# Final-norm output tail: ordering of the PSUM reads by the Scalar and Vector engines, with the matching semaphore counts

A Trainium2 kernel in raw Bass, reviewed for correctness before it was run.

## The reference

~~~python
import jax, jax.numpy as jnp
from jax import lax
import numpy as np
D_MODEL = 2048
BATCH = 1
SEQ = 256
DEPTH = 1
DEC_BATCH = 8
DEC_SEQ = 4
PAST_LEN = 1024
PAGE_SIZE = 128
MLSTM_HEADS = 8
MLSTM_DH = 128
MLSTM_W = MLSTM_HEADS * MLSTM_DH
MLSTM_CHUNK = 64
MOBA_HEADS = 8
MOBA_DH = 128
MOBA_W = MOBA_HEADS * MOBA_DH
MOBA_BLOCK = 256
MOBA_TOPK = 3
MOBA_QCHUNK = 32
N_MEM = 256
XATTN_HEADS = 4
XATTN_DH = 128
XATTN_W = XATTN_HEADS * XATTN_DH
D_FF = -(-8 * D_MODEL // (3 * 256)) * 256
NORM_EPS = 1e-6
IN_SPLITS = (MLSTM_W, MLSTM_W, MLSTM_W, MLSTM_W, 2 * MLSTM_HEADS, MOBA_W, MOBA_W, MOBA_W, D_MODEL, D_MODEL)
IN_WIDTH = sum(IN_SPLITS)
IN_OFFSETS = tuple(sum(IN_SPLITS[:i + 1]) for i in range(len(IN_SPLITS) - 1))
kernel_name = 'hybrid_mlstm_moba_xattn_decode_step'
def rms_norm(x, g):
    xf = x.astype(jnp.float32)
    y = xf * lax.rsqrt(jnp.mean(xf * xf, axis=-1, keepdims=True) + NORM_EPS)
    return (y * g.astype(jnp.float32)).astype(x.dtype)
def alibi_slopes(n):
    return jnp.exp2(-8.0 * jnp.arange(1, n + 1, dtype=jnp.float32) / n)
def mlstm_chunkwise(q, k, v, ig, lf, C0, n0, m0):
    B, T, H, DH = q.shape
    L = MLSTM_CHUNK if T % MLSTM_CHUNK == 0 else T
    nc = T // L
    def chunks(a):
        return jnp.moveaxis(a.reshape((B, nc, L) + a.shape[2:]), 1, 0)
    causal = jnp.tril(jnp.ones((L, L), dtype=bool))[None, :, :, None]
    def step(carry, xs):
        C, n, m = carry
        qc, kc, vc, igc, lfc = xs
        b = jnp.cumsum(lfc, axis=1)
        logw = jnp.where(causal, b[:, :, None, :] - b[:, None, :, :] + igc[:, None, :, :], -jnp.inf)
        log_prev = b + m[:, None, :]
        m_t = jnp.maximum(log_prev, jnp.max(logw, axis=2))
        w = jnp.exp(logw - m_t[:, :, None, :])
        w_prev = jnp.exp(log_prev - m_t)
        s = jnp.einsum('bjhd,bshd->bjsh', qc, kc) * w
        num = jnp.einsum('bjsh,bshe->bjhe', s, vc) + w_prev[..., None] * jnp.einsum('bjhd,bhde->bjhe', qc, C)
        den = jnp.sum(s, axis=2) + w_prev * jnp.einsum('bjhd,bhd->bjh', qc, n)
        h = num / jnp.maximum(jnp.abs(den), jnp.exp(-m_t))[..., None]
        m_end = m_t[:, -1]
        w_end = jnp.exp(b[:, -1:] - b + igc - m_end[:, None])
        decay = jnp.exp(b[:, -1] + m - m_end)
        C = decay[..., None, None] * C + jnp.einsum('bsh,bshd,bshe->bhde', w_end, kc, vc)
        n = decay[..., None] * n + jnp.einsum('bsh,bshd->bhd', w_end, kc)
        return (C, n, m_end), h
    (C, n, m), hs = lax.scan(step, (C0, n0, m0), (chunks(q), chunks(k), chunks(v), chunks(ig), chunks(lf)))
    return jnp.moveaxis(hs, 0, 1).reshape(B, T, H, DH), C, n, m
def moba_attention(q, pos, k_all, v_all):
    B, T, H, DH = q.shape
    NB = k_all.shape[1] // MOBA_BLOCK
    kb = k_all.reshape(B, NB, MOBA_BLOCK, H, DH)
    vb = v_all.reshape(B, NB, MOBA_BLOCK, H, DH)
    kbar = jnp.mean(kb, axis=2, dtype=jnp.float32)
    topk = min(MOBA_TOPK, NB)
    slopes = alibi_slopes(H)
    qb = MOBA_QCHUNK if T % MOBA_QCHUNK == 0 else T
    nq = T // qb
    q_chunks = jnp.moveaxis(q.reshape(B, nq, qb, H, DH), 1, 0)
    pos_chunks = pos.reshape(nq, qb)
    b_idx = jnp.arange(B)[:, None, None, None]
    h_idx = jnp.arange(H)[None, None, :, None]
    blk_ids = jnp.arange(NB)
    offs = jnp.arange(MOBA_BLOCK)
    def attend(args):
        qq, pp = args
        own = pp // MOBA_BLOCK
        gate = jnp.einsum('bthd,bnhd->bthn', qq.astype(jnp.float32), kbar)
        past_blk = (blk_ids[None, :] < own[:, None])[None, :, None, :]
        gate = jnp.where(past_blk, gate, -jnp.inf)
        _, top = lax.top_k(gate, topk)
        own_b = jnp.broadcast_to(own[None, :, None, None], (B, qb, H, 1)).astype(top.dtype)
        sel = jnp.concatenate([top, own_b], axis=-1)
        blk_ok = jnp.concatenate([top < own_b, jnp.ones_like(own_b, dtype=bool)], axis=-1)
        kg = kb[b_idx, sel, :, h_idx]
        vg = vb[b_idx, sel, :, h_idx]
        dist = pp[None, :, None, None, None] - (sel[..., None] * MOBA_BLOCK + offs)
        ok = blk_ok[..., None] & (dist >= 0)
        s = (jnp.einsum('bthd,bthnkd->bthnk', qq, kg).astype(jnp.float32)
             - slopes[None, None, :, None, None] * dist.astype(jnp.float32))
        s = jnp.where(ok, s, -jnp.inf)
        p = jax.nn.softmax(s.reshape(B, qb, H, -1), axis=-1).reshape(s.shape)
        return jnp.einsum('bthnk,bthnkd->bthd', p.astype(vg.dtype), vg).astype(q.dtype)
    out = lax.map(attend, (q_chunks, pos_chunks))
    return jnp.moveaxis(out, 0, 1).reshape(B, T, H, DH)
def memory_kv(mem, norm_mem, w_xk, w_xv):
    B, M, _ = mem.shape
    mn = rms_norm(mem, norm_mem)
    return ((mn @ w_xk).reshape(B, M, XATTN_HEADS, XATTN_DH),
            (mn @ w_xv).reshape(B, M, XATTN_HEADS, XATTN_DH))
def cross_attend(xn, mem_k, mem_v, w_xq, w_xo):
    B, T, _ = xn.shape
    q = (xn @ w_xq).reshape(B, T, XATTN_HEADS, XATTN_DH) * (XATTN_DH ** -0.5)
    s = jnp.einsum('bthd,bmhd->bhtm', q, mem_k).astype(jnp.float32)
    p = jax.nn.softmax(s, axis=-1).astype(mem_v.dtype)
    o = jnp.einsum('bhtm,bmhd->bthd', p, mem_v).reshape(B, T, XATTN_W).astype(xn.dtype)
    return o @ w_xo
def decoder_layer(x, pos, C0, n0, m0, past_k, past_v, mem_k, mem_v, W):
    B, T, _ = x.shape
    f32 = jnp.float32
    xn = rms_norm(x, W['norm_mix'])
    q_m, k_m, v_m, o_m, if_pre, q_a, k_a, v_a, g_m, g_a = jnp.split(xn @ W['w_in'], IN_OFFSETS, axis=-1)
    gates = if_pre.astype(f32) + W['b_if'].astype(f32)
    ig = gates[..., :MLSTM_HEADS]
    lf = jax.nn.log_sigmoid(gates[..., MLSTM_HEADS:])
    hm = lambda a: a.reshape(B, T, MLSTM_HEADS, MLSTM_DH).astype(f32)
    h_m, C, n, m = mlstm_chunkwise(hm(q_m), hm(k_m) * (MLSTM_DH ** -0.5), hm(v_m), ig, lf,
                                   C0.astype(f32), n0.astype(f32), m0.astype(f32))
    h_m = (h_m * lax.rsqrt(jnp.mean(h_m * h_m, axis=-1, keepdims=True) + NORM_EPS)
           * W['mh_gain'].astype(f32).reshape(MLSTM_HEADS, MLSTM_DH))
    h_m = (h_m.reshape(B, T, MLSTM_W) * jax.nn.sigmoid(o_m.astype(f32))).astype(x.dtype)
    ha = lambda a: a.reshape(B, T, MOBA_HEADS, MOBA_DH)
    k_a, v_a = ha(k_a), ha(v_a)
    if past_k is None:
        k_all, v_all = k_a, v_a
    else:
        k_all = jnp.concatenate([past_k, k_a.astype(past_k.dtype)], axis=1)
        v_all = jnp.concatenate([past_v, v_a.astype(past_v.dtype)], axis=1)
    pad = (-k_all.shape[1]) % MOBA_BLOCK
    if pad:
        k_all = jnp.pad(k_all, ((0, 0), (0, pad), (0, 0), (0, 0)))
        v_all = jnp.pad(v_all, ((0, 0), (0, pad), (0, 0), (0, 0)))
    h_a = moba_attention(ha(q_a) * (MOBA_DH ** -0.5), pos, k_all, v_all).reshape(B, T, MOBA_W)
    u = jax.nn.sigmoid(g_m) * (h_m @ W['w_proj_m']) + jax.nn.sigmoid(g_a) * (h_a @ W['w_proj_a'])
    x = x + u @ W['w_out']
    x = x + cross_attend(rms_norm(x, W['norm_xattn']), mem_k, mem_v, W['w_xq'], W['w_xo'])
    xf = rms_norm(x, W['norm_ffn'])
    x = x + (jax.nn.silu(xf @ W['w_ffn_gate']) * (xf @ W['w_ffn_up'])) @ W['w_ffn_down']
    return x, k_a, v_a, C, n, m
def setup_inputs(seed: int = 0) -> dict:
    key = jax.random.key(seed)
    ks = iter(jax.random.split(key, 48))
    n_pages = PAST_LEN // PAGE_SIZE
    n_used = DEC_BATCH * n_pages
    n_phys = n_used + max(1, n_used // 4)
    D, L = D_MODEL, DEPTH
    def nrm(shape, scale=1.0):
        return scale * jax.random.normal(next(ks), shape, jnp.float32)
    def gain(n):
        return 1.0 + nrm((L, n), 0.01)
    page_table = jax.random.permutation(next(ks), n_phys)[:n_used].reshape(DEC_BATCH, n_pages).astype(jnp.int32)
    b_if = jnp.concatenate([nrm((L, MLSTM_HEADS), 0.1),
                            jnp.linspace(3.0, 6.0, MLSTM_HEADS, dtype=jnp.float32)[None] + nrm((L, MLSTM_HEADS), 0.1)], axis=-1)
    return {
        'x_prompt': nrm((BATCH, SEQ, D)),
        'x_sample': nrm((DEC_BATCH, DEC_SEQ, D)),
        'cache_k': nrm((L, n_phys, PAGE_SIZE, MOBA_HEADS, MOBA_DH)),
        'cache_v': nrm((L, n_phys, PAGE_SIZE, MOBA_HEADS, MOBA_DH)),
        'cache_mem_k': nrm((L, DEC_BATCH, N_MEM, XATTN_HEADS, XATTN_DH)),
        'cache_mem_v': nrm((L, DEC_BATCH, N_MEM, XATTN_HEADS, XATTN_DH)),
        'state_C': nrm((L, DEC_BATCH, MLSTM_HEADS, MLSTM_DH, MLSTM_DH), 0.5),
        'state_n': 0.5 * jnp.abs(nrm((L, DEC_BATCH, MLSTM_HEADS, MLSTM_DH))),
        'state_m': nrm((L, DEC_BATCH, MLSTM_HEADS)),
        'page_table': page_table,
        'mem_prompt': nrm((BATCH, N_MEM, D)),
        'norm_mix': gain(D),
        'w_in': nrm((L, D, IN_WIDTH), D ** -0.5),
        'b_if': b_if,
        'mh_gain': gain(MLSTM_W),
        'w_proj_m': nrm((L, MLSTM_W, D), MLSTM_W ** -0.5),
        'w_proj_a': nrm((L, MOBA_W, D), MOBA_W ** -0.5),
        'w_out': nrm((L, D, D), D ** -0.5),
        'norm_xattn': gain(D),
        'norm_mem': gain(D),
        'w_xq': nrm((L, D, XATTN_W), D ** -0.5),
        'w_xk': nrm((L, D, XATTN_W), D ** -0.5),
        'w_xv': nrm((L, D, XATTN_W), D ** -0.5),
        'w_xo': nrm((L, XATTN_W, D), XATTN_W ** -0.5),
        'norm_ffn': gain(D),
        'w_ffn_gate': nrm((L, D, D_FF), D ** -0.5),
        'w_ffn_up': nrm((L, D, D_FF), D ** -0.5),
        'w_ffn_down': nrm((L, D_FF, D), D_FF ** -0.5),
        'norm_final': 1.0 + nrm((D,), 0.01),
    }
def reference(x_prompt, x_sample, cache_k, cache_v, cache_mem_k, cache_mem_v, state_C, state_n, state_m,
              page_table, mem_prompt, norm_mix, w_in, b_if, mh_gain, w_proj_m, w_proj_a, w_out,
              norm_xattn, norm_mem, w_xq, w_xk, w_xv, w_xo, norm_ffn, w_ffn_gate, w_ffn_up, w_ffn_down,
              norm_final):
    B, T, _ = x_prompt.shape
    DB, TS, _ = x_sample.shape
    past = page_table.shape[1] * cache_k.shape[2]
    pos_p = jnp.arange(T, dtype=jnp.int32)
    pos_s = past + jnp.arange(TS, dtype=jnp.int32)
    hp, hs = x_prompt, x_sample
    kp_l, vp_l, Cp_l, np_l, mp_l, mkp_l, mvp_l = [], [], [], [], [], [], []
    ks_l, vs_l, Cs_l, ns_l, ms_l = [], [], [], [], []
    for l in range(DEPTH):
        W = dict(norm_mix=norm_mix[l], w_in=w_in[l], b_if=b_if[l], mh_gain=mh_gain[l],
                 w_proj_m=w_proj_m[l], w_proj_a=w_proj_a[l], w_out=w_out[l],
                 norm_xattn=norm_xattn[l], w_xq=w_xq[l], w_xo=w_xo[l],
                 norm_ffn=norm_ffn[l], w_ffn_gate=w_ffn_gate[l], w_ffn_up=w_ffn_up[l],
                 w_ffn_down=w_ffn_down[l])
        mk_p, mv_p = memory_kv(mem_prompt, norm_mem[l], w_xk[l], w_xv[l])
        C0 = jnp.zeros((B, MLSTM_HEADS, MLSTM_DH, MLSTM_DH), jnp.float32)
        n0 = jnp.zeros((B, MLSTM_HEADS, MLSTM_DH), jnp.float32)
        m0 = jnp.zeros((B, MLSTM_HEADS), jnp.float32)
        hp, kp, vp, Cp, n_p, mp = decoder_layer(hp, pos_p, C0, n0, m0, None, None, mk_p, mv_p, W)
        past_k = cache_k[l][page_table].reshape(DB, past, MOBA_HEADS, MOBA_DH)
        past_v = cache_v[l][page_table].reshape(DB, past, MOBA_HEADS, MOBA_DH)
        hs, k_s, v_s, Cs, n_s, ms = decoder_layer(hs, pos_s, state_C[l], state_n[l], state_m[l],
                                                  past_k, past_v, cache_mem_k[l], cache_mem_v[l], W)
        kp_l.append(kp); vp_l.append(vp); Cp_l.append(Cp); np_l.append(n_p); mp_l.append(mp)
        mkp_l.append(mk_p); mvp_l.append(mv_p)
        ks_l.append(k_s); vs_l.append(v_s); Cs_l.append(Cs); ns_l.append(n_s); ms_l.append(ms)
    y_prompt = rms_norm(hp, norm_final)
    y_sample = rms_norm(hs, norm_final)
    k_prompt = jnp.stack(kp_l)
    v_prompt = jnp.stack(vp_l)
    C_prompt = jnp.stack(Cp_l).astype(state_C.dtype)
    n_prompt = jnp.stack(np_l).astype(state_n.dtype)
    m_prompt = jnp.stack(mp_l).astype(state_m.dtype)
    mem_k_prompt = jnp.stack(mkp_l)
    mem_v_prompt = jnp.stack(mvp_l)
    k_sample = jnp.stack(ks_l).astype(cache_k.dtype)
    v_sample = jnp.stack(vs_l).astype(cache_v.dtype)
    C_sample = jnp.stack(Cs_l).astype(state_C.dtype)
    n_sample = jnp.stack(ns_l).astype(state_n.dtype)
    m_sample = jnp.stack(ms_l).astype(state_m.dtype)
    return (y_prompt, y_sample, k_prompt, v_prompt, C_prompt, n_prompt, m_prompt, mem_k_prompt, mem_v_prompt,
            k_sample, v_sample, C_sample, n_sample, m_sample)
_drawn_inputs = setup_inputs
def setup_inputs(seed=0):
    import zlib
    import numpy as np
    out = dict(_drawn_inputs(seed))
    spreads = {}
    factors = {'norm_mix': 3.188,
     'mh_gain': 8.0,
     'norm_xattn': 8.0,
     'norm_mem': 5.703,
     'norm_ffn': 7.738,
     'norm_final': 5.702}
    for name, (base, spread) in spreads.items():
        noise = np.random.default_rng([zlib.crc32(name.encode()), seed]).standard_normal(out[name].shape)
        drawn = base * np.exp(spread * noise) if base else spread * noise
        out[name] = __import__('jax').numpy.asarray(drawn.astype(out[name].dtype))
    for name, factor in factors.items():
        out[name] = (out[name] * factor).astype(out[name].dtype)
    return out
~~~

## The kernel before

This version failed with a data race:

~~~text
PsumBankConflict: PSUM bank conflict (core 0): Activation READ(bank2) and the earlier DVE READ(bank2) both use PSUM bank 2, partitions 0-31, and nothing orders them: the earlier instruction is DVE instruction #1443 and engine Activation is only synchronized with DVE instructions through #1442. Two engines may not access one 2048-byte PSUM bank within the same 32-partition quadrant at the same time, reads included and whether or not their bytes overlap (here partitions 0-127 on DVE and 0-127 on Activation): the bank is one single-ported RAM per partition and the hardware does not arbitrate. On trn2 the NEFF runs to completion and NRT reports TRAINIUM_NC_ERROR_TYPE_PSUM_COLLISION (NRT_EXEC_COMPLETED_WITH_ERR, code 1004), a colliding read can return corrupted data and a colliding Activation or DVE write is mostly dropped; measured for every pairing of a PE write, an Activation read or write and a DVE read or write in one block, clean across quadrants and across banks. Order the two with a semaphore wait, or put them on different banks. (neuron-cc's scheduler fences such pairs, in a pass concourse does not run; Tile serializes the accesses to each PSUM bank.)
Prior Instruction I-4156 : DVE TensorTensor wait:S[y_tile_transposed]>=7 out=[dt.float32@y_tok_186_set+1536:[[6144, 128], [1, 256]]] in=[dt.float32@bank2_set:[[512, 128], [1, 256]], dt.float32@y_gain_187_set+1536:[[2048, 128], [1, 256]]] op=AluOpType.mult 
[cut]
~~~

Parts that the change does not touch are left out, as marked.

~~~python
import numpy as np
import concourse.bass as bass
from concourse import mybir
from contextlib import ExitStack
F32 = mybir.dt.float32
F32R = mybir.dt.float32r
I32 = mybir.dt.int32
ACT = mybir.ActivationFunctionType
ALU = mybir.AluOpType
AX = mybir.AxisListType.X
ds = bass.ds
P = 128
D = 2048
KT = D // P
TP, NB, TS = 256, 8, 4
NS = NB * TS
NT = TP + NS
H, DH = 8, 128
XH = 4
FF = 5632
PAGES, PAST = 8, 1024
BLOCKS = 4
MEM = 256
FH = FF // P // 2
FU = FH // 2
OWN = NS - TS
NEG = -1e30
EPS = 1e-6
SCALE = float(DH) ** -0.5
W_IF = 4 * H * DH
W_QA = W_IF + 2 * H
W_GM = W_QA + 3 * H * DH
W_GA = W_GM + D
SLOTS = 3
UNIT = KT * 256
CONST = dict(ident=128, cadd=384, cdist=384, sadd=32, tri=128, tris=32, lastp=128, lasts=32,
             bmask=8, lastm=8, slopes=8, rank=4)
CW = sum(CONST.values())
# ... lines 39 to 70 left out
class Phase:
# ... lines 72 to 100 left out
    def evacs(self, i, t):
        return i * (self.tiles // 2) + (self.tile0 + t) // 2
def wait(eng, sem, value):
    if not (isinstance(value, int) and value <= 0):
        eng.wait_ge(sem, value)
# ... lines 106 to 125 left out
def build(nc, a, o):
    N_PHYS = a["cache_k"].shape[1]
# ... lines 128 to 149 left out
    with ctx:
# ... lines 151 to 160 left out
        def sem(name):
            return ctx.enter_context(nc.semaphore(name))
# ... lines 163 to 174 left out
        K = {}
# ... lines 176 to 232 left out
        DP = put("d_P", [NS, PAST + NS])
        PT = put("d_PT", [P, PAGES + 1, NS])
# ... lines 235 to 237 left out
        U = put("x_u", [P, KT, NT])
# ... lines 239 to 269 left out
        top[0] = xn_at
        yout, gbc = put("y_tok", [P, 3, D]), put("y_gain", [P, D])
        ytile = put("y_tile", [P, 2, NT])
        yss, yms, yr, yu = put("y_ss", [P, 3, 8]), put("y_ms", [P, 3]), put("y_r", [P, 3]), put("y_u", [P, 3])
        assert top[0] <= xn_end
        B = [ctx.enter_context(nc.psum_tensor(f"bank{b}", [P, 512], F32)) for b in range(8)]
        G = B[0:2]
        PARAMS = 16 * 13
        ML_DVE, MO_DVE = 38, 7
# ... lines 279 to 312 left out
        f_a, f_hi, f_lo = sems("f_", "a_ready hi lo")
        y_gain, y_x, y_t, y_ev, y_sq, y_ms, y_ln, y_r, y_dve, y_act, y_out = sems("y_",
            "gain_in tile_ready tile_transposed tile_copied tile_squared ms_ready ln_ready r_ready rows_by_dve rows_by_act stored")
        block = ctx.enter_context(nc.Block())
# ... lines 317 to 328 left out
        def _(sp):
# ... lines 330 to 419 left out
            for t, q, ready, at_least in ((0, 0, y_dve, 1), (1, 0, y_act, 1), (0, 1, y_dve, 2), (1, 1, y_act, 2),
# ... lines 421 to 423 left out
                dst = yp[t] if t < 2 else o["y_sample"].rearrange("b t d -> (b t) d")
                sp.dma_start(dst[:, cols], yout[0:(P, P, NS)[t], t, cols]).then_inc(y_out, 16)
            sp.wait_ge(y_out, 96)
        @block.gpsimd
        def _(gp):
# ... lines 429 to 474 left out
            gp.wait_ge(gemm_done, p_dn[1].conv(0, 0))
            gp.dma_start(gbc[:], a["norm_final"].partition_broadcast(P)).then_inc(y_gain, 16)
            gp.wait_ge(c_out, 64)
            gp.wait_ge(m_c0s, 128)
# ... lines 479 to 483 left out
        def _(act):
            ac = Chain(act, ach)
            def hi(ph, i, u, c, src):
                act.wait_ge(landed[ph.slot(u)], ph.landed(i, u))
                wait(act, gemm_done, ph.conv(i, c - 1))
                nc.scalar.activation(like(wh[ph.half(c)], src), src, ACT.Copy).then_inc(hi_ready, 1)
            def norm(q, src, n):
                sq, _, nms, nr, nu = later_scratch if q else first_scratch
                for k in range(0, KT, 2):
                    wait(act, sq_used, KT * q + k - 3)
                    nc.scalar.activation(sq[:, k % 4, 0:n], src[:, k, :], ACT.Square).then_inc(sq_ready, 1)
                act.wait_ge(ms_ready, q + 1)
# ... lines 496 to 627 left out
            def mo_body(i, gemm, attn):
                for j in range(6):
# ... lines 630 to 642 left out
                    if gemm and j == 5:
                        wait(act, a_vs, 48 * i)
                        wait(act, a_vcp, i)
                        tok_copy(a_vtr, i + 1, (B[4], B[5]), vst, a_vc)
            mo_body(0, True, False)
# ... lines 648 to 718 left out
                    norm_hi(1, MEM, j - 1, mxh)
            mem_hi(0)
            norm_hi(1, MEM, 3, mxh)
            mem_hi(1)
            for j in range(2, 8):
                mem_hi(j)
                mem_evac(j - 2)
                if j == 4:
                    act.wait_ge(evac_done[0], p_mem.evacs(0, (0 + p_mem.tile0) % 2))
                    act.wait_ge(evac_done[1], p_mem.evacs(0, (1 + p_mem.tile0) % 2))
                    norm(2, xT, NT)
                if j > 4:
                    norm_hi(2, NT, j - 5, xh)
            xq_hi(0)
            mem_evac(6)
            norm_hi(2, NT, 3, xh)
            xq_hi(1)
            mem_evac(7)
            for n in range(4):
                act.wait_ge(c_kvt, n + 1)
                a_copy((mVt, mKt)[n // 2][:, n % 2, :], B[2 + n][:]).then_inc(c_kvc, 1)
            for j in range(2, 6):
                if j < 4:
                    xq_hi(j)
                t = j - 2
                act.wait_ge(gemm_done, p_xq.conv(0, t + 1))
                nc.scalar.activation(xq[:, t, :], G[p_xq.bank(t)][:, 0:NT], ACT.Copy, scale=SCALE).then_inc(evac_done[p_xq.bank(t)], 1)
            act.wait_ge(c_step, c_x)
            for h in range(XH):
                for r in range(2):
                    last = nc.scalar.activation(xP[:, h, r, :], xP[:, h, r, :], ACT.Exp, bias=xmx[:, h, r:r + 1], accum_out=xsm[:, h, r:r + 1])
            last.then_inc(c_step, 1)
            k_copies(xKT, d_tr, d_ss, d_kta, 128, 0, 0, a_copy)
            act.wait_ge(c_step, c_ptr)
            for h in range(XH):
                last = a_copy(xPT[:, h, :], B[2 + h][:])
            last.then_inc(c_step, 1)
            act.wait_ge(c_sstep, c_sx)
            for u in range(2):
                last = nc.scalar.activation(xDP[:, u, :], xDP[:, u, :], ACT.Exp, bias=smx[:, u:u + 1], accum_out=ssm[:, u:u + 1])
            last.then_inc(c_sstep, 1)
            act.wait_ge(c_sstep, c_spt)
            a_copy(xPTs[:], B[2][:].rearrange("p (m c) -> p m c", c=P)).then_inc(c_sstep, 1)
            act.wait_ge(c_ctx, 3)
            a_copy(ctxh[:], octx[:]).then_inc(c_chi, 1)
            for j in range(4):
                hi(p_xo, 0, j // 2, j, xo_src(j))
            act.wait_ge(c_xo, 4)
            act.wait_ge(c_out, 64)
            hi(p_up[0], 0, 0, 0, src256(p_up[0].slot(0), 0))
            norm(3, xT, NT)
            for g_ in range(4):
                norm_hi(3, NT, g_, xh)
            def up_evac(f, i, t):
                ph = p_up[f]
                act.wait_ge(gemm_done, ph.conv(i, t + 1))
                a_copy(fg[:, t, :], G[ph.bank(t)][:, 0:NT])
                nc.scalar.activation(fe[:, t, :], G[ph.bank(t)][:, 0:NT], ACT.Exp, scale=-1.0).then_inc(evac_done[ph.bank(t)], 1)
            def up_hi(f, i):
                act.wait_ge(f_a, i * 2 + (2 + f * FH))
                a_copy(fah[:, ds(i * 2, 2), :], fa[:]).then_inc(f_hi, 1)
            def up_body(f, i, first):
                for j in range(4):
                    if j or f or not first:
                        hi(p_up[f], i, j // 2, j, src256(p_up[f].slot(j // 2), j % 2))
                    if j == 2 and not first:
                        up_hi(f, i - 1)
                    if j >= 2:
                        up_evac(f, i, j - 2)
            for f in range(2):
                up_body(f, 0, True)
                with act.Fori(1, FH // 2) as i:
                    up_body(f, i, False)
                def dn_hi(i, j):
                    hi(p_dn[f], i, j // 2, j, src256(p_dn[f].slot(j // 2), j % 2)[:, 0:FU])
                dn_hi(0, 0)
                up_hi(f, FH // 2 - 1)
                for j in range(1, 4):
                    dn_hi(0, j)
                if f == 0:
                    with act.Fori(1, 8) as i:
                        for j in range(4):
                            dn_hi(i, j)
            def y_square(i):
                act.wait_ge(y_t, i + 1)
                wait(act, y_sq, i)
                for t in range(3):
                    rows_ = (P, P, NS)[t]
                    last = nc.scalar.activation(B[5 + t][0:rows_, 0:256], B[2 + t][0:rows_, 0:256], ACT.Square,
                                                accum_out=yss[0:rows_, t, ds(i, 1)])
                last.then_inc(y_sq, 1)
            for j in range(4):
                dn_hi(1, j)
            with act.Fori(2, 8) as i:
                for j in range(4):
                    dn_hi(i, j)
                    if j == 0:
                        y_square(i - 2)
            y_square(6)
            y_square(7)
            act.wait_ge(y_ms, 1)
            nc.scalar.activation(yu[:], yms[:], ACT.Ln).then_inc(y_ln, 1)
            act.wait_ge(y_ln, 1)
            nc.scalar.activation(yr[:], yu[:], ACT.Exp, scale=-0.5).then_inc(y_r, 1)
            act.wait_ge(y_r, 2)
            act.wait_ge(y_ev, 8)
            for q in range(2):
                cols = slice(q * (D // 2), (q + 1) * (D // 2))
                nc.scalar.activation(yout[:, 1, cols], yout[:, 1, cols], ACT.Copy, scale=yr[:, 1:2]).then_inc(y_act, 1)
        @block.vector
        def _(dve):
            dc = Chain(dve, dch)
            def lo(ph, i, u, c, src):
                dve.wait_ge(hi_ready, ph.conv(i, c + 1))
                nc.vector.tensor_tensor(like(wl[ph.half(c)], src), src, like(wh[ph.half(c)], src).bitcast(F32),
                                        ALU.subtract).then_inc(slot_read[ph.slot(u)], 1)
            def norm(q, src, n, lo_first=None):
                sq, _, nms, nr, nu = later_scratch if q else first_scratch
                for k in range(1, KT, 2):
                    wait(dve, sq_used, KT * q + k - 3)
                    nc.vector.tensor_tensor(sq[:, k % 4, 0:n], src[:, k, :], src[:, k, :], ALU.mult).then_inc(sq_odd, 1)
                if lo_first:
                    lo_first()
                dve.wait_ge(sq_used, KT * (q + 1))
                nc.vector.tensor_scalar(nms[:, 0:n], B[2][:, 0:n], 1.0 / D, EPS, ALU.mult, ALU.add).then_inc(ms_ready, 1)
                dve.wait_ge(r_ready, q + 1)
                dve.wait_ge(ms_ready, q + 1)
                dc.run(nc.vector.tensor_tensor(nu[:, 0:n], nr[:, 0:n], nr[:, 0:n], ALU.mult))
                dc.sync()
                dc.run(nc.vector.tensor_tensor(nu[:, 0:n], nu[:, 0:n], nms[:, 0:n], ALU.mult))
                dc.sync()
                dc.run(nc.vector.tensor_scalar(nu[:, 0:n], nu[:, 0:n], -0.5, 1.5, ALU.mult, ALU.add))
                dc.sync()
                dc.run(nc.vector.tensor_tensor(nr[:, 0:n], nr[:, 0:n], nu[:, 0:n], ALU.mult))
                dc.sync()
            def norm_x(q, src, gain, n, g_):
                _, ntmp, _, nr, _ = later_scratch if q else first_scratch
                if g_ >= 2:
                    dve.wait_ge(xn_ready, 4 * q + g_ - 1)
                for m in range(4):
                    k = 4 * g_ + m
                    last = nc.vector.scalar_tensor_tensor(ntmp[:, g_ % 2, m, 0:n], src[:, k, :], gains[:, gain + k:gain + k + 1],
                                                          nr[:, 0:n], ALU.mult, ALU.mult)
                last.then_inc(nt_ready, 1)
            def norm_lo(q, n, g_, dh, dl):
                ntmp = (later_scratch if q else first_scratch)[1]
                dve.wait_ge(nh_ready, 4 * q + g_ + 1)
                nc.vector.tensor_tensor(dl[:, 4 * g_:4 * g_ + 4, 0:n], ntmp[:, g_ % 2, :, 0:n],
                                        dh[:, 4 * g_:4 * g_ + 4, 0:n].bitcast(F32), ALU.subtract).then_inc(xn_ready, 1)
            def norm_step(q, src, gain, n, g_, dh, dl):
                norm_x(q, src, gain, n, g_)
                if g_:
                    norm_lo(q, n, g_ - 1, dh, dl)
                if g_ == 3:
                    norm_lo(q, n, 3, dh, dl)
            def norm_apply(q, src, gain, n):
                for g_ in range(4):
                    norm_step(q, src, gain, n, g_, xh, xl)
            for n in (1, 3, 5, 7):
                dve.wait_ge(tp_done, n + 1)
                t, k4 = n // 4, n % 4
                nc.vector.tensor_copy(xT[:, 4 * k4:4 * k4 + 4, t * P:(t + 1) * P],
                                      B[2 + n % 4][:].rearrange("p (k c) -> p k c", c=P)).then_inc(tp_odd, 1)
            dve.wait_ge(gains_t, 1)
            nc.vector.tensor_copy(gains[:], B[6][:, 0:88]).then_inc(gains_set, 1)
            nc.vector.tensor_copy(n0T[:], B[7][:, 0:64]).then_inc(gains_set, 1)
            dve.wait_ge(gains_set, 2)
            dve.wait_ge(tp_even, 5)
            dve.wait_ge(tp_odd, 4)
            norm(0, xT, NT, lambda: lo(p_gate, 0, 0, 0, gate_src))
            norm_apply(0, xT, 0, NT)
            dve.wait_ge(g_step, g_t)
            dve.wait_ge(m_mem, 1)
            dc.run(nc.vector.tensor_copy(gtok[:, 0:2, :], B[3][:, 0:32].rearrange("p (r c) -> p r c", c=16)))
            nc.vector.tensor_copy(gtok[0:32, 2, :], B[3][0:32, 32:48]).then_inc(g_step, 1)
            dve.wait_ge(g_step, g_tok)
            dve.wait_ge(g_step, g_abs)
            dc.sync()
            nc.vector.scalar_tensor_tensor(lf[:], gtok[:, :, H:2 * H], 0.0, lf[:], ALU.min, ALU.subtract).then_inc(g_step, 1)
            dc.run(nc.vector.memset(btok[:], 0.0))
            dc.sync()
            dve.wait_ge(g_step, g_cum)
            dc.run(nc.vector.tensor_copy(btok[:, 0:2, :], B[4][:, 0:16].rearrange("p (r c) -> p r c", c=H)))
            dc.run(nc.vector.tensor_copy(btok[0:32, 2, :], B[4][0:32, 16:24]))
            dc.sync()
            nc.vector.tensor_tensor(atok[:], gtok[:, :, 0:H], btok[:], ALU.subtract).then_inc(g_step, 1)
            dve.wait_ge(g_step, g_aT)
            nc.vector.tensor_copy(aT[:], B[5][0:H, 0:NT]).then_inc(g_step, 1)
            dve.wait_ge(g_step, g_aTs)
            dve.wait_ge(params_in, PARAMS)
# ... lines 909 to 923 left out
            def ml_attn(p, j):
                pair = ds(2 * p, 2)
                if j == 0:
# ... lines 927 to 930 left out
                    for hh in range(2):
                        A = B[4 + hh]
# ... lines 933 to 980 left out
                if j == 3:
                    dve.wait_ge(m_s3, p + 1)
                    for hh in range(2):
                        N = B[2 + hh]
# ... lines 985 to 1135 left out
            D_DVE = 13
# ... lines 1137 to 1266 left out
                dve.wait_ge(c_rows, u + 1)
                for h in range(XH):
                    last = nc.vector.tensor_copy(octx[:, h, TP + 16 * u:TP + 16 * u + 16].rearrange("p (b t) -> p b t", t=TS),
                                                 B[2 + u][:, h * P:(h + 1) * P].rearrange("p (b c) -> p b c", c=NS)[:, :, h * TS:(h + 1) * TS])
            last.then_inc(c_ctx, 1)
            dve.wait_ge(c_ctx, 3)
            dve.wait_ge(c_chi, 1)
            nc.vector.tensor_tensor(ctxl[:], octx[:], ctxh[:].bitcast(F32), ALU.subtract).then_inc(c_clo, 1)
            def xo_add(c):
                dve.wait_ge(gemm_done, p_xo.conv(0, c + 1))
                for m in range(4):
                    last = nc.vector.tensor_tensor(xT[:, 4 * c + m, :], xT[:, 4 * c + m, :], B[4 * (c % 2) + m][:, 0:NT], ALU.add)
                last.then_inc(c_xo, 1)
            for j in range(6):
                if j < 4:
                    lo(p_xo, 0, j // 2, j, xo_src(j))
                if j >= 2:
                    xo_add(j - 2)
            dve.wait_ge(c_xo, 4)
            dve.wait_ge(c_out, 64)
            norm(3, xT, NT, lambda: lo(p_up[0], 0, 0, 0, src256(p_up[0].slot(0), 0)))
            norm_apply(3, xT, 48, NT)
            def up_sig(f, i, t):
                dve.wait_ge(evac_done[p_up[f].bank(t)], p_up[f].evacs(i, t) + 1)
                dc.run(nc.vector.tensor_scalar(fe[:, t, :], fe[:, t, :], 1.0, None, ALU.add))
                dc.sync()
                dc.run(nc.vector.reciprocal(fe[:, t, :], fe[:, t, :]))
                dc.sync()
                dc.run(nc.vector.tensor_tensor(fg[:, t, :], fg[:, t, :], fe[:, t, :], ALU.mult))
                dc.sync()
            def up_mul(f, i, t):
                dve.wait_ge(gemm_done, p_up[f].conv(i, t + 3))
                nc.vector.tensor_tensor(fa[:, t, :], fg[:, t, :], G[p_up[f].bank(t + 2)][:, 0:NT], ALU.mult).then_inc(f_a, 1)
                nc.vector.engine_nop().then_inc(evac_done[p_up[f].bank(t + 2)], 1)
            def up_lo(f, i):
                dve.wait_ge(f_hi, i + (1 + f * (FH // 2)))
                nc.vector.tensor_tensor(fal[:, ds(i * 2, 2), :], fa[:], fah[:, ds(i * 2, 2), :].bitcast(F32), ALU.subtract).then_inc(f_lo, 1)
            def up_body(f, i, first):
                for j in range(4):
                    if j < 2 and not first:
                        up_mul(f, i - 1, j)
                    if j or not first:
                        lo(p_up[f], i, j // 2, j, src256(p_up[f].slot(j // 2), j % 2))
                    if j >= 2:
                        up_sig(f, i, j - 2)
                    if j == 2 and not first:
                        up_lo(f, i - 1)
                if not first:
                    dve.wait_ge(f_lo, i + f * (FH // 2))
            for f in range(2):
                up_body(f, 0, True)
                with dve.Fori(1, FH // 2) as i:
                    dc.loop(i - 1, 6)
                    up_body(f, i, False)
                dc.end(FH // 2 - 1)
                ph = p_dn[f]
                up_mul(f, FH // 2 - 1, 0)
                lo(ph, 0, 0, 0, src256(ph.slot(0), 0)[:, 0:FU])
                up_mul(f, FH // 2 - 1, 1)
                up_lo(f, FH // 2 - 1)
                def dn_body(i, first):
                    for j in range(4):
                        if j or not first:
                            lo(ph, i, j // 2, j, src256(ph.slot(j // 2), j % 2)[:, 0:FU])
                        if j < 2 and not first:
                            add_to_x(ph, i - 1, j, j + 2, ds(i * 2 + (j - 2), 1))
                dn_body(0, True)
                if f == 0:
                    with dve.Fori(1, 8) as i:
                        dn_body(i, False)
                    add_to_x(ph, 7, 0, 2, ds(14, 1))
                    lo(p_up[1], 0, 0, 0, src256(p_up[1].slot(0), 0))
                    add_to_x(ph, 7, 1, 3, ds(15, 1))
                dve.wait_ge(f_lo, (f + 1) * (FH // 2))
            def y_tile(i, j):
                dve.wait_ge(gemm_done, ph.conv(i, j + 3))
                wait(dve, y_t, i)
                nc.vector.tensor_tensor(ytile[:, j:j + 1, :], xT[:, ds(i * 2 + j, 1), :], G[ph.bank(j + 2)][:, 0:NT].unsqueeze(1),
                                        ALU.add).then_inc(y_x, 1)
                nc.vector.engine_nop().then_inc(evac_done[ph.bank(j + 2)], 1)
            def y_copy(i):
                dve.wait_ge(y_t, i + 1)
                for t in range(3):
                    rows_ = (P, P, NS)[t]
                    last = nc.vector.tensor_tensor(yout[0:rows_, t, ds(i * 256, 256)], B[2 + t][0:rows_, 0:256],
                                                   gbc[0:rows_, ds(i * 256, 256)], ALU.mult)
                last.then_inc(y_ev, 1)
            def y_body(i, copy):
                for j in range(4):
                    lo(ph, i, j // 2, j, src256(ph.slot(j // 2), j % 2)[:, 0:FU])
                    if j < 2:
                        y_tile(i - 1, j)
                if copy:
                    y_copy(i - 2)
            dve.wait_ge(gemm_done, ph.conv(0, 0))
            nc.vector.memset(yss[:], 0.0)
            y_body(1, False)
            dve.wait_ge(y_gain, 16)
            with dve.Fori(2, 8) as i:
                y_body(i, True)
            y_copy(6)
            y_tile(7, 0)
            y_tile(7, 1)
            y_copy(7)
            dve.wait_ge(y_sq, 8)
            dc.run(nc.vector.reduce_sum(yms[:], yss[:], AX))
            dc.sync()
            nc.vector.tensor_scalar(yms[:], yms[:], 1.0 / D, EPS, ALU.mult, ALU.add).then_inc(y_ms, 1)
            dve.wait_ge(y_r, 1)
            dc.run(nc.vector.tensor_tensor(yu[:], yr[:], yr[:], ALU.mult))
            dc.sync()
            dc.run(nc.vector.tensor_tensor(yu[:], yu[:], yms[:], ALU.mult))
            dc.sync()
            dc.run(nc.vector.tensor_scalar(yu[:], yu[:], -0.5, 1.5, ALU.mult, ALU.add))
            dc.sync()
            nc.vector.tensor_tensor(yr[:], yr[:], yu[:], ALU.mult).then_inc(y_r, 1)
            dve.wait_ge(y_r, 2)
            dve.wait_ge(y_ev, 8)
            for t in (0, 2):
                for q in range(2):
                    rows_, cols = (P, P, NS)[t], slice(q * (D // 2), (q + 1) * (D // 2))
                    nc.vector.tensor_scalar(yout[0:rows_, t, cols], yout[0:rows_, t, cols], yr[0:rows_, t:t + 1], None,
                                            ALU.mult).then_inc(y_dve, 1)
        @block.tensor
        def _(pe):
            mm = nc.tensor.matmul
            def tile(ph, i, u, c, t, n=NT, x_sem=None, x0=0, x=None):
                s, half, bank = ph.slot(u), ph.half(c), ph.bank(t)
                rh, rl = x or (xh, xl)
                pe.wait_ge(slot_read[s], ph.reads(i, u, c % 2 + 1))
                wait(pe, evac_done[bank], ph.evacs(i, t))
                for k in range(KT):
                    out = G[bank][:, 0:n]
                    if x_sem and k % 4 == 0:
                        pe.wait_ge(x_sem, x0 + k // 4 + 1)
                    mm(out, wh[half][:, k, :], rh[:, k, 0:n], start=k == 0, stop=False)
                    mm(out, wh[half][:, k, :], rl[:, k, 0:n], start=False, stop=False)
                    last = mm(out, wl[half][:, k, :], rh[:, k, 0:n], start=False, stop=k == KT - 1)
                last.then_inc(gemm_done, 1)
            def norm(q, n):
                sq = (later_scratch if q else first_scratch)[0]
                for k in range(KT):
                    pe.wait_ge((sq_ready, sq_odd)[k % 2], KT // 2 * q + k // 2 + 1)
                    mm(B[2][:, 0:n], ones[:], sq[:, k % 4, 0:n], start=k == 0, stop=k == KT - 1).then_inc(sq_used, 1)
            def one(out, lhsT, rhs, start=True, stop=True):
                return mm(out, lhsT, rhs, start=start, stop=stop)
            def tr(out, src):
                n = src.shape[0]
                return nc.tensor.transpose(out, src, ident[0:n, 0:n])
            pe.wait_ge(const_in, 16)
            pe.wait_ge(ones_set, 1)
            for n in range(9):
                t, k4 = n // 4, n % 4
                pe.wait_ge(landed[t // 2], 16 * (2, 1)[t // 2])
                if n >= 4:
                    pe.wait_ge((tp_even, tp_odd)[n % 2], (n - 4) // 2 + 1)
                if n < 8:
                    for k in range(4):
                        kk = 4 * k4 + k
                        last = tr(B[2 + n % 4][:, k * P:(k + 1) * P], raw[0][:, t * D + kk * P:t * D + (kk + 1) * P])
                else:
                    for k in range(KT):
                        last = tr(B[2][:, k * NS:(k + 1) * NS], raw[1][0:NS, k * P:(k + 1) * P])
                last.then_inc(tp_done, 1)
            pe.wait_ge(params_in, PARAMS)
            tr(B[6][:, 0:88], grow[:])
            tr(B[7][:, 0:64], n0raw[:]).then_inc(gains_t, 1)
            pe.drain().then_inc(slot_read[0], 1)
            pe.drain().then_inc(slot_read[1], 1)
            pe.wait_ge(tp_even, 5)
            norm(0, NT)
            tile(p_gate, 0, 0, 0, 0, x_sem=xn_ready)
            pe.wait_ge(evac_done[0], 1)
            pe.wait_ge(m_mem, 1)
            tr(B[3][:, 0:16], gT[:, 0:P])
            tr(B[3][:, 16:32], gT[:, P:TP])
            tr(B[3][0:32, 32:48], gT[:, TP:NT]).then_inc(g_step, 1)
            pe.wait_ge(g_step, g_lf)
            one(B[4][:, 0:8], K["tri"], lf[:, 0, :])
            one(B[4][:, 8:16], ones[:], lf[:, 0, :], stop=False)
            one(B[4][:, 8:16], K["tri"], lf[:, 1, :], start=False)
            one(B[4][0:32, 16:24], K["tris"][0:32], lf[0:32, 2, :]).then_inc(g_step, 1)
            pe.wait_ge(g_step, g_a)
            tr(B[5][0:8, 0:P], atok[:, 0, :])
            tr(B[5][0:8, P:TP], atok[:, 1, :])
            tr(B[5][0:8, TP:NT], atok[0:32, 2, :]).then_inc(g_step, 1)
            pe.wait_ge(g_step, g_aTs)
            n0v = n0T[:].rearrange("p (b h) -> p h b", h=H)
            def rows(banks, src, n):
                for hh in range(2):
                    tr(banks[hh][:, 0:P], src[:, hh, 0:P])
                    tr(banks[hh][:, P:2 * P], src[:, hh, P:TP])
                    last = tr(banks[hh][0:32, 2 * P:3 * P], src[:, hh, TP:NT])
                return last
            def ml_attn(p, j):
                if j == 0:
                    pe.wait_ge(evac_done[p_ml.bank(5)], p_ml.evacs(p, 5) + 1)
                    pe.wait_ge(evac_done[p_ml.bank(4)], p_ml.evacs(p, 4) + 1)
                    pe.wait_ge(m_arow, 2 * p + 2)
                    pe.wait_ge(m_c0in, 32 * p + 32)
                    pe.wait_ge(m_vc, 2 * p + 2)
                    for hh in range(2):
# ... lines 1469 to 1492 left out
                if j == 3:
                    pe.wait_ge(m_swt, 2 * p + 2)
                    pe.wait_ge(m_kw, p + 1)
                    for hh in range(2):
                        N = B[2 + hh]
# ... lines 1498 to 1727 left out
            pe.wait_ge(c_step, c_pn)
            for h in range(XH):
                for m in range(2):
                    for r in range(2):
                        last = tr(B[2 + h][:, m * MEM + r * P:m * MEM + (r + 1) * P], xP[:, h, r, m * P:(m + 1) * P])
            last.then_inc(c_step, 1)
            pe.wait_ge(c_step, c_ptc)
            pe.wait_ge(c_sstep, c_sx)
            for h in range(XH):
                for m in range(2):
                    last = one(B[6 + h // 2][:, (h % 2) * TP:(h % 2 + 1) * TP], mVt[:, m, h * P:(h + 1) * P], xPT[:, h, m * MEM:(m + 1) * MEM],
                               start=m == 0, stop=m == 1)
                if h % 2:
                    last.then_inc(c_pv, 1)
            pe.wait_ge(c_sstep, c_spn)
            for u in range(2):
                for m in range(2):
                    last = tr(B[2][:, (2 * u + m) * P:(2 * u + m + 1) * P], xDP[:, u, m * P:(m + 1) * P])
            last.then_inc(c_sstep, 1)
            pe.wait_ge(c_sstep, c_spc)
            pe.wait_ge(c_ctx, 2)
            for u in range(2):
                s = p_xv.slot(u)
                pe.wait_ge(landed[s], p_xv.landed(0, u))
                for b in range(4):
                    for m in range(2):
                        c = (2 * b + m) * XH * DH
                        last = one(B[5 + u][b * NS:(b + 1) * NS, :], xPTs[:, 2 * u + m, b * NS:(b + 1) * NS], raw[s][:, c:c + XH * DH],
                                   start=m == 0, stop=m == 1)
                last.then_inc(slot_read[s], 1)
                pe.drain().then_inc(c_spv, 1)
            for u in range(2):
                pe.wait_ge(c_st, u + 1)
                for h in range(XH):
                    last = tr(B[2 + u][:, h * P:(h + 1) * P], xrow[:, u, h * P:(h + 1) * P])
                last.then_inc(c_rows, 1)
            pe.wait_ge(c_clo, 1)
            for c in range(4):
                half = p_xo.half(c)
                pe.wait_ge(slot_read[p_xo.slot(c // 2)], p_xo.reads(0, c // 2, c % 2 + 1))
                if c >= 2:
                    pe.wait_ge(c_xo, c - 1)
                wv = [w[half][:].rearrange("p k c -> p (k c)").rearrange("p (k c) -> p k c", c=512) for w in (wh, wl)]
                for m in range(4):
                    out = B[4 * (c % 2) + m][:, 0:NT]
                    for k in range(XH):
                        cols = slice(m * P, (m + 1) * P)
                        mm(out, wv[0][:, k, cols], ctxh[:, k, :], start=k == 0, stop=False)
                        mm(out, wv[0][:, k, cols], ctxl[:, k, :], start=False, stop=False)
                        last = mm(out, wv[1][:, k, cols], ctxh[:, k, :], start=False, stop=k == XH - 1)
                last.then_inc(gemm_done, 1)
            pe.wait_ge(c_xo, 4)
            norm(3, NT)
            for f in range(2):
                if f:
                    pe.wait_ge(evac_done[0], p_up[1].evacs(0, p_up[1].tile0 % 2))
                for j in range(4):
                    tile(p_up[f], 0, j // 2, j, j, x_sem=None if j or f else xn_ready, x0=12)
                with pe.Fori(1, FH // 2) as i:
                    for j in range(4):
                        tile(p_up[f], i, j // 2, j, j)
                ph = p_dn[f]
                def dn_tile(i, j, first):
                    u, t, half = j // 2, j % 2, ph.half(j)
                    if first and j % 2 == 0:
                        pe.wait_ge(f_lo, f * (FH // 2) + (FU // 2 + 1, FH // 2)[u])
                    pe.wait_ge(slot_read[ph.slot(u)], ph.reads(i, u, t + 1))
                    if u == 0:
                        pe.wait_ge(evac_done[ph.bank(t)], ph.evacs(i, t))
                    out = G[ph.bank(t)][:, 0:NT]
                    for k in range(FU):
                        kk = u * FU + k
                        mm(out, wh[half][:, k, :], fah[:, kk, :], start=kk == 0, stop=False)
                        mm(out, wh[half][:, k, :], fal[:, kk, :], start=False, stop=False)
                        last = mm(out, wl[half][:, k, :], fah[:, kk, :], start=False, stop=kk == FH - 1)
                    last.then_inc(gemm_done, 1)
                for j in range(4):
                    dn_tile(0, j, True)
                if f == 0:
                    with pe.Fori(1, 8) as i:
                        for j in range(4):
                            dn_tile(i, j, False)
            def y_transpose(i):
                pe.wait_ge(y_x, 2 * i + 2)
                wait(pe, y_ev, i)
                wait(pe, y_sq, i)
                for j in range(2):
                    for t in range(3):
                        rows_ = (P, P, NS)[t]
                        last = tr(B[2 + t][0:rows_, j * P:(j + 1) * P], ytile[:, j, t * P:t * P + rows_])
                last.then_inc(y_t, 1)
            def y_body(i):
                for j in range(4):
                    dn_tile(i, j, False)
                    if j == 2:
                        y_transpose(i - 1)
            y_body(1)
            with pe.Fori(2, 8) as i:
                y_body(i)
            y_transpose(7)
OUTS = dict(
    y_prompt=(1, TP, D), y_sample=(NB, TS, D), k_prompt=(1, 1, TP, H, DH), v_prompt=(1, 1, TP, H, DH),
    C_prompt=(1, 1, H, DH, DH), n_prompt=(1, 1, H, DH), m_prompt=(1, 1, H),
    mem_k_prompt=(1, 1, MEM, XH, DH), mem_v_prompt=(1, 1, MEM, XH, DH),
    k_sample=(1, NB, TS, H, DH), v_sample=(1, NB, TS, H, DH), C_sample=(1, NB, H, DH, DH),
    n_sample=(1, NB, H, DH), m_sample=(1, NB, H))
def kernel(**inputs):
    import concourse.bacc as bacc
    from concourse.bass_utils import run_bass_kernel_spmd
    nc = bacc.Bacc("TRN2", target_bir_lowering=False, num_devices=1)
    arrays, a, o = {}, {}, {}
    blob, dec = constants()
    for name, x in list(inputs.items()) + [("blob", blob), ("dec", dec)]:
        x = np.ascontiguousarray(x)
        arrays[f"{name}_dram"] = x
        a[name] = nc.dram_tensor(f"{name}_dram", x.shape, mybir.dt.from_np(x.dtype), kind="ExternalInput").ap()
    for name, shape in OUTS.items():
        o[name] = nc.dram_tensor(f"out_{name}_dram", shape, F32, kind="ExternalOutput").ap()
    build(nc, a, o)
    r = run_bass_kernel_spmd(nc, [arrays], core_ids=[0])
    return tuple(r.results[0][f"out_{name}_dram"] for name in OUTS)
~~~

## The change

The last down projection is pipelined with the final norm. Each pair of row tiles is transposed into banks 2 to 4, the Vector engine multiplies them by the gain into `yout`, and the Scalar engine squares them to collect the sums. The change lets only one of the two engines read a bank at a time: `y_copy` signals `y_ev` after each bank, and `y_square` waits for that bank's signal before it reads. The totals on `y_ev` become three per step, 24 in all, and every consumer's wait is rescaled to match.

~~~diff
--- before.py
+++ after.py
@@ -799,11 +799,11 @@
                     with act.Fori(1, 8) as i:
                         for j in range(4):
                             dn_hi(i, j)
             def y_square(i):
-                act.wait_ge(y_t, i + 1)
                 wait(act, y_sq, i)
                 for t in range(3):
+                    act.wait_ge(y_ev, 3 * i + (t + 1))
                     rows_ = (P, P, NS)[t]
                     last = nc.scalar.activation(B[5 + t][0:rows_, 0:256], B[2 + t][0:rows_, 0:256], ACT.Square,
                                                 accum_out=yss[0:rows_, t, ds(i, 1)])
                 last.then_inc(y_sq, 1)
@@ -820,9 +820,9 @@
             nc.scalar.activation(yu[:], yms[:], ACT.Ln).then_inc(y_ln, 1)
             act.wait_ge(y_ln, 1)
             nc.scalar.activation(yr[:], yu[:], ACT.Exp, scale=-0.5).then_inc(y_r, 1)
             act.wait_ge(y_r, 2)
-            act.wait_ge(y_ev, 8)
+            act.wait_ge(y_ev, 24)
             for q in range(2):
                 cols = slice(q * (D // 2), (q + 1) * (D // 2))
                 nc.scalar.activation(yout[:, 1, cols], yout[:, 1, cols], ACT.Copy, scale=yr[:, 1:2]).then_inc(y_act, 1)
         @block.vector
@@ -1347,11 +1347,10 @@
             def y_copy(i):
                 dve.wait_ge(y_t, i + 1)
                 for t in range(3):
                     rows_ = (P, P, NS)[t]
-                    last = nc.vector.tensor_tensor(yout[0:rows_, t, ds(i * 256, 256)], B[2 + t][0:rows_, 0:256],
-                                                   gbc[0:rows_, ds(i * 256, 256)], ALU.mult)
-                last.then_inc(y_ev, 1)
+                    nc.vector.tensor_tensor(yout[0:rows_, t, ds(i * 256, 256)], B[2 + t][0:rows_, 0:256],
+                                            gbc[0:rows_, ds(i * 256, 256)], ALU.mult).then_inc(y_ev, 1)
             def y_body(i, copy):
                 for j in range(4):
                     lo(ph, i, j // 2, j, src256(ph.slot(j // 2), j % 2)[:, 0:FU])
                     if j < 2:
@@ -1380,9 +1379,9 @@
             dc.run(nc.vector.tensor_scalar(yu[:], yu[:], -0.5, 1.5, ALU.mult, ALU.add))
             dc.sync()
             nc.vector.tensor_tensor(yr[:], yr[:], yu[:], ALU.mult).then_inc(y_r, 1)
             dve.wait_ge(y_r, 2)
-            dve.wait_ge(y_ev, 8)
+            dve.wait_ge(y_ev, 24)
             for t in (0, 2):
                 for q in range(2):
                     rows_, cols = (P, P, NS)[t], slice(q * (D // 2), (q + 1) * (D // 2))
                     nc.vector.tensor_scalar(yout[0:rows_, t, cols], yout[0:rows_, t, cols], yr[0:rows_, t:t + 1], None,
@@ -1808,9 +1807,9 @@
                         for j in range(4):
                             dn_tile(i, j, False)
             def y_transpose(i):
                 pe.wait_ge(y_x, 2 * i + 2)
-                wait(pe, y_ev, i)
+                wait(pe, y_ev, 3 * i)
                 wait(pe, y_sq, i)
                 for j in range(2):
                     for t in range(3):
                         rows_ = (P, P, NS)[t]
~~~

## The check

The check is the build for the chip, then a run in the instruction-level simulator with its race detector on. The run must end, and the outputs must be finite and agree with the reference within bounds. The ways it can end:

A. it passes
B. a data race: two accesses to the same memory (SBUF, PSUM or DRAM) that nothing orders, a PSUM bank conflict among them
C. a semaphore race: a wait that different increments can meet, or an increment or clear that is not ordered with a wait and can change what the wait sees
D. deadlock or hang: instructions wait on each other for ever, whether the build finds the cycle, the simulator stops, or the run times out
E. NaN or inf turns up in an output or on the way
F. wrong values: finite, but they differ from the reference by more than the check allows
G. a read of memory that was never written or still holds another tile's data, or an access out of bounds
H. the build refuses the kernel: no space, an operand or instruction that the hardware rules do not allow, or a check of the builder such as low-precision accumulation
I. the chip stops the program with an error

## The review, before the run

**Banks 2 to 4, the reported conflict.** The writer is PE in `y_transpose(i)`. The readers are DVE in `y_copy(i)` and ACT in `y_square(i)`. `act.wait_ge(y_ev, 3 * i + (t + 1))` now puts each ACT read after the DVE read of the same bank. Dropping the `y_t` wait on ACT is sound, because DVE waited `y_t >= i + 1` before it raised `y_ev`. PE reuses the banks only after `y_ev >= 3 * i` and `y_sq >= i`. The pairwise order is right.

**Counts.** `y_copy` runs for i = 0..7 with three increments each, so `y_ev` ends at 24, and both final waits ask for 24. PE's `3 * i` means that copies 0..i-1 are done. Only DVE raises `y_ev`, so no wait can be met by different increments.

**Where the new wait sits in program order.** This is the place that deserves the least trust. ACT's loop is:

`dn_hi(i, j)` followed by `if j == 0: y_square(i - 2)`

So on trip i ACT runs `dn_hi(i,0)`, `y_square(i-2)`, then `dn_hi(i,1)`, `dn_hi(i,2)` and `dn_hi(i,3)`.

DVE's `y_body(i, True)` runs `lo` for j = 0..3, with `y_tile(i-1, 0)` and `y_tile(i-1, 1)` among them. Only after that loop does it reach `if copy: y_copy(i - 2)`. Each `lo` begins with `dve.wait_ge(hi_ready, ph.conv(i, c + 1))`, which needs `dn_hi(i, c)` from ACT.

Take trip i = 2, the first with a copy:
- ACT finishes `dn_hi(2,0)`, enters `y_square(0)` and waits for `y_ev >= 1`.
- No `y_copy` has run yet. `y_body(1, False)` makes none, so `y_ev` is 0.
- DVE does `lo(2,0)` and `y_tile(1,0)`, then waits in the `lo` for j = 1 for the `hi_ready` count of `dn_hi(2,1)`.
- `dn_hi(2,1)` stands behind `y_square(0)` in ACT's stream, and the first `y_ev` increment stands behind `lo(2,1)`, `lo(2,2)` and `lo(2,3)` in DVE's stream.

That is a cycle between ACT and DVE. `hi_ready` rises once per `hi`, and only in `hi`, so no spare count frees DVE. PE cannot help: its second tile of the trip needs the `slot_read` that the blocked `lo` would give.

The old report agrees with this order. Its DVE instruction waits for `y_tile_transposed >= 7` and writes at offset 1536 = 6·256, so it is `y_copy(6)`, after the loop. Inside the loop the old code was already ordered the other way: `y_square(i-2)`, then `dn_hi(i,3)`, `hi_ready`, `lo(i,3)`, `y_copy(i-2)`. The new wait asks for the reverse of that existing chain.

**After the loop.** `y_square(6)` and `y_square(7)` need only `y_copy(6)` and `y_copy(7)`, which have no `lo` in front of them. The new order would work there.

**Checked and found safe.**
- Banks 5 to 7 are scratch that only ACT writes in this tail, and `wait(act, y_sq, i)` spaces the trips.
- `yss` is cleared before the `y_tile` signals that lead to any `y_square`, and it is reduced only after `y_sq >= 8`.
- G banks are released through `evac_done` and are not touched by the change.
- Expressions such as `3 * (i - 2) + 1` have the same form as `2 * i + 2` with `i - 1`, which the earlier version already built.
- Shapes, dtypes and arithmetic are unchanged.

**Chances.** A 2%, B 2%, C 1%, D 93%, E 0.5%, F 0.5%, G 0.3%, H 0.5%, I 0.2%.

Forecast: D.

## The result

The version deadlocked.

~~~text
DeadlockException: Deadlock detected!
simulate(): machine quiescent with 6 timeline(s) still parked — deadlock:
  core 0 I-10201: parked on SemWait { wait: SyncWait { sync_type: semaphore, id: 107, ant_name: Some("slot_read0"), wait_mode: sem_ge_reg, wait_value: None, wait_reg: Some("PE_tmp_10197") }, receive_overhead_ns: 12 }
  core 0 I-10350: parked on SemWait { wait: SyncWait { sync_type: semaphore, id: 96, ant_name: Some("barrier_Pool_Activation_PE_DVE_SP_gather"), wait_mode: sem_ge_imm, wait_value: Some(4), wait_reg: None }, receive_overhead_ns: 8 }
  core 0 I-10502: parked on SemWait { wait: SyncWait { sync_type: semaphore, id: 234, ant_name: Some("y_tile_copied"), wait_mode: sem_ge_reg, wait_value: None, wait_reg: Some("Activation_tmp_2384") }, receive_overhead_ns: 4 }
  core 0 I-1084: parked on SemWait { wait: SyncWait { sync_type: semaphore, id: 107, ant_name: Some("slot_read0"), wait_mode: sem_ge_reg, wait_value: None, wait_reg: Some("SP_tmp_1081") }, receive_overhead_ns: 0 }
  core 0 I-4116: parked on SemWait { wait: SyncWait { sync_type: semaphore, id: 110, ant_name: Some("hi_ready"), wait_mode: sem_ge_reg, wait_value: None, wait_reg: Some("DVE_tmp_4113") }, receive_overhead_ns: 7 }
  core 0 I-4118: parked on DeviceAcquire { device: Engine { engine: DVE, component: WAIT_STAGE }, role: OTHER, parts: DeviceParts { mask: 65535, mode: 0 } }
  Core 0: DVE waits for ACT, ACT waits for DVE.
  The program has branches, so an instruction said to be still to come may never run.
  Core 0: DVE is stuck at I-4116 (TensorTensor, kernel.py:833): hi_ready (Sem110) is 266 and must be >= 267. ACT I-2378 (Activation, kernel.py:489) adds 1 on each pass of its loop, and ACT is stuck in that loop at I-10502; 3 more instructions would add to it.
  Core 0: ACT is stuck at I-10502 (FusedRegOps, just before kernel.py:807): y_tile_copied (Sem234) is 0 and must be >= 1. DVE I-4140 (TensorTensor, kernel.py:1351) would add 1, but comes 11 instructions after I-4116, where DVE is stuck; 8 more instructions would add to it.
  Core 0: PE is stuck at I-10201 (RegisterAlu, just before kernel.py:1799): slot_read0 (Sem107) is 136 and must be >= 137. DVE I-4094 (TensorTensor, kernel.py:833) adds 1 on each pass of its loop, and DVE is stuck in that loop at I-4116; 1 more instruction would add to it.
  Core 0: SP is stuck at I-1084 (EventSemaphore, just before kernel.py:334): slot_read0 (Sem107) is 136 and must be >= 137. DVE I-4094 (TensorTensor, kernel.py:833) adds 1 on each pass of its loop, and DVE is stuck in that loop at I-4116; 1 more instruction would add to it.
[cut]
~~~

## The repair

A later version passed the same check. Against the failing version:

~~~diff
--- before.py
+++ after.py
@@ -806,19 +806,19 @@
                     rows_ = (P, P, NS)[t]
                     last = nc.scalar.activation(B[5 + t][0:rows_, 0:256], B[2 + t][0:rows_, 0:256], ACT.Square,
                                                 accum_out=yss[0:rows_, t, ds(i, 1)])
                 last.then_inc(y_sq, 1)
             for j in range(4):
                 dn_hi(1, j)
             with act.Fori(2, 8) as i:
                 for j in range(4):
                     dn_hi(i, j)
-                    if j == 0:
+                    if j == 1:
                         y_square(i - 2)
             y_square(6)
             y_square(7)
             act.wait_ge(y_ms, 1)
             nc.scalar.activation(yu[:], yms[:], ACT.Ln).then_inc(y_ln, 1)
             act.wait_ge(y_ln, 1)
             nc.scalar.activation(yr[:], yu[:], ACT.Exp, scale=-0.5).then_inc(y_r, 1)
             act.wait_ge(y_r, 2)
             act.wait_ge(y_ev, 24)
@@ -1349,20 +1349,20 @@
                 for t in range(3):
                     rows_ = (P, P, NS)[t]
                     nc.vector.tensor_tensor(yout[0:rows_, t, ds(i * 256, 256)], B[2 + t][0:rows_, 0:256],
                                             gbc[0:rows_, ds(i * 256, 256)], ALU.mult).then_inc(y_ev, 1)
             def y_body(i, copy):
                 for j in range(4):
                     lo(ph, i, j // 2, j, src256(ph.slot(j // 2), j % 2)[:, 0:FU])
                     if j < 2:
                         y_tile(i - 1, j)
-                if copy:
-                    y_copy(i - 2)
+                    if copy and j == 1:
+                        y_copy(i - 2)
             dve.wait_ge(gemm_done, ph.conv(0, 0))
             nc.vector.memset(yss[:], 0.0)
             y_body(1, False)
             dve.wait_ge(y_gain, 16)
             with dve.Fori(2, 8) as i:
                 y_body(i, True)
             y_copy(6)
             y_tile(7, 0)
             y_tile(7, 1)
~~~

## Which parts matter

Each of these was run through the same check:

- only the part of the repair at lines 815 to 815 (from `if j == 0:`) of the failing version: deadlocked, as before
- only the part of the repair at lines 1358 to 1359 (from `if copy:`) of the failing version: deadlocked, as before

## Why

**The lines.** The fault lies between the new wait and its place in the loop. `y_square` now begins each bank with `act.wait_ge(y_ev, 3 * i + (t + 1))`. Only `y_copy` raises `y_ev`.

**Code order on each engine, trip i of the last loop.**
- ACT: `dn_hi(i, 0)`, `y_square(i - 2)`, then `dn_hi(i, 1)`, `dn_hi(i, 2)`, `dn_hi(i, 3)`.
- DVE: `lo` for j = 0, `y_tile(i - 1, 0)`, `lo` for j = 1, `y_tile(i - 1, 1)`, `lo` for j = 2 and j = 3, and only then `y_copy(i - 2)`.

Each `lo` opens with `dve.wait_ge(hi_ready, ph.conv(i, c + 1))`, which needs the `hi` of the same c.

**The cycle.** The awaited value fixes the trip. The tool reports `y_tile_copied (Sem234) is 0 and must be >= 1`, and 3·0 + 1 = 1, so this is `y_square(0)` at t = 0, called in trip i = 2. `y_body(1, False)` makes no copy, so `y_ev` is still 0.

ACT has issued `dn_hi(2, 0)` and stops there. DVE has run `lo` for j = 0 and stops in `lo` for j = 1, because `hi_ready (Sem110) is 266 and must be >= 267`. The missing increment is `dn_hi(2, 1)`, which stands after `y_square(0)` on ACT. The missing `y_ev` increment stands after three `lo` calls on DVE: the tool says I-4140 `comes 11 instructions after I-4116`. So ACT waits for DVE and DVE waits for ACT.

PE and SP are victims. Both want `slot_read0` at 137 while it is 136, and the stuck `lo` would give that increment.

**Why the earlier version got past this point.** There `y_square` waited for `y_t` and for ACT's own `y_sq`, not for `y_ev`. In the loop, `y_square(i - 2)` came first and led through `dn_hi(i, 3)` and `lo` to `y_copy(i - 2)`. The reported conflict was in `y_copy(6)`, after the loop: it waits for 7 on `y_t` and writes at offset 1536 = 6·256. The change asked for the opposite order everywhere, the loop included, and left the calls where they were.

**The repair.** Both hunks are needed; either alone deadlocked.
- `if j == 1:` on ACT puts `dn_hi(i, 1)` ahead of `y_square(i - 2)`. Alone, it only moves the stop: by the code, DVE then waits in `lo` for j = 2, whose `dn_hi` is behind `y_square`.
- `if copy and j == 1:` inside the DVE loop puts `y_copy(i - 2)` right after `lo` for j = 1 and `y_tile(i - 1, 1)`. Alone, DVE still stops in `lo` for j = 1, since `dn_hi(i, 1)` is behind `y_square`.

With both, everything in front of `y_copy(i - 2)` in trip i on DVE needs from ACT's trip i only `dn_hi(i, 0)` and `dn_hi(i, 1)`, and both stand ahead of `y_square(i - 2)` on ACT. PE's `y_transpose(i - 2)`, which the copy also needs, belongs to trip i - 1. The wait order becomes acyclic and the bank order stays, so this is a cure. The later version passed the same check.

**Not settled.** Leaving `y_copy` at the end of the trip and moving only `y_square` behind `dn_hi(i, 3)` also looks acyclic by the code (not run). The absolute `hi_ready` counts rest on the omitted part of `Phase`. The printed text of the partial runs does not show where they stopped.

## On a chip

The fault would hang a chip too. ACT and DVE each run their own in-order stream and nothing else supplies the missing increments, so the run would end in an execution timeout. The Trainium skill's page "Debugging Trainium Hangs" lists an unsatisfiable set of semaphore waits as a cause of hangs; no chip run is shown.

## The review in hindsight

The review was right, in letter and in mechanism. The deciding step was to write out both engines' program order for trip i = 2 and to place the first `y_ev` increment behind "`lo(2,1)`, `lo(2,2)` and `lo(2,3)` in DVE's stream", with `dn_hi(2,1)` behind `y_square(0)` on ACT. The tool names the same two waits and the same starting count of 0.

It also read the old report correctly. By decoding offset 1536 as `y_copy(6)` it saw that the conflict lay after the loop, and that inside the loop the old code already ordered the two reads the other way. The pairwise bank order and the total of 24, both correct, did not lead it to stop early. Its remark that the new order would work for `y_square(6)` and `y_square(7)` fits the repair, which leaves those calls alone. The runs show no real flaw in it.

## What to carry to other kernels

When a wait is added to fix a race, write the program order of both engines around it for one loop trip. Check that the awaited increment does not stand behind something that the waiter itself supplies later in its own stream. Correct totals and a correct pairwise order do not exclude a cycle. If the new wait reverses an order that already runs through another semaphore, the calls on both engines may have to move together: here each move alone still deadlocked.
